# A change to a kernel

A Trainium2 kernel in raw Bass. Each change is traced through the code before it is run; then its result is given, and at the end why.

## The inputs

From the reference program:

~~~python
D_MODEL = 1024
BATCH = 1
SEQ = 256
DEPTH = 2
N_EVEN = (DEPTH + 1) // 2
N_ODD = DEPTH // 2
N_SUB = 3
RMS_EPS = 1e-6
FFN_RES = 0.5
D_FF = ((8 * D_MODEL // 3 + 127) // 128) * 128
POOL_WINDOWS = (2, 4, 8, 16)
POOL_GROUPS = len(POOL_WINDOWS)
POOL_DIM = D_MODEL // 2
POOL_GROUP_DIM = POOL_DIM // POOL_GROUPS
D_SSM = D_MODEL
SSD_HEADDIM = 64
SSD_HEADS = D_SSM // SSD_HEADDIM
SSD_GROUPS = 2
D_STATE = 128
CONV_K = 4
CONV_DIM = D_SSM + 2 * SSD_GROUPS * D_STATE
SSD_CHUNK = 128
IN_AB = POOL_DIM + D_SSM + CONV_DIM + SSD_HEADS
OUT_AB = POOL_DIM + D_SSM
MLA_HEADS = 16
QK_NOPE = 64
QK_ROPE = 32
V_DIM = 64
Q_LORA = 768
KV_LORA = 256
IN_MLA = Q_LORA + KV_LORA + QK_ROPE
ROPE_THETA = 10000.0
Q_BLOCK = 128
DEPTH_2 = 1
MEM_LEN = 256
HEAD_DIM = 64
N_HEADS = D_MODEL // HEAD_DIM
N_KV_GROUPS = 4
HEADS_PER_GROUP = N_HEADS // N_KV_GROUPS
CMP_BLOCK = 32
CMP_STRIDE = 16
SEL_BLOCK = 64
SEL_TOP_N = 16
WINDOW = 512
SEL_Q_CHUNK = 16
CONV_CH = D_MODEL
CONV_WIDTH = 31
def setup_inputs(seed=0):
    out = dict(first_inputs(seed))
    for name, value in second_inputs(seed + 1).items():
        if name != "x":
            out[name + "_2"] = value
    return out
def setup_inputs(seed=0):
    import zlib
    import numpy as np
    out = dict(_drawn_inputs(seed))
    spreads = {}
    factors = {'pool_scale': 6.117,
     'ssd_conv_b': 7.591,
     'ssd_d': 8.0,
     'ssd_norm_g': 4.305,
     'mla_q_norm_g': 8.0,
     'mla_kv_norm_g': 8.0,
     'norm_mix_g_2': 6.385,
     'conv_dw_b_2': 11.392,
     'conv_ln_g_2': 23.351,
     'conv_ln_b_2': 21.917,
     'cmp_pos_2': 3.568,
     'norm_x_g_2': 168.146,
     'norm_ffn_g_2': 11.502,
     'final_norm_g_2': 22.836}
    for name, (base, spread) in spreads.items():
        noise = np.random.default_rng([zlib.crc32(name.encode()), seed]).standard_normal(out[name].shape)
        drawn = base * np.exp(spread * noise) if base else spread * noise
        out[name] = __import__('jax').numpy.asarray(drawn.astype(out[name].dtype))
    for name, factor in factors.items():
        out[name] = (out[name] * factor).astype(out[name].dtype)
    return out
~~~

## The kernel

This version passes the check below. Parts that the changes do not touch are left out, as marked.

~~~python
from contextlib import ExitStack
import math
import numpy as np
import concourse.bass as bass
from concourse import mybir
F32 = mybir.dt.float32
F32R = mybir.dt.float32r
I32 = mybir.dt.int32
ALU = mybir.AluOpType
ACT = mybir.ActivationFunctionType
AX = mybir.AxisListType.X
P = 128
D = 1024
L = 256
QT = L // P
KT = D // P
FF = 2816
FT = FF // P
FG = FT // 2
# ... lines 20 to 22 left out
RING = 6
MODC = 512
N_MOD = 2 * 9 * D // MODC
HEADS = 16
N_CMP = (L - 32) // 16 + 1
COLS = [("c", 8), ("mod_b", 144), ("norm_g", 48), ("pool_scale", 4), ("conv_w", 48), ("conv_b", 12),
# ... lines 29 to 40 left out
COL, NCOL = offsets(COLS)
# ... lines 42 to 49 left out
def build(nc, a):
    n_stream = N_BLOCKS
    ctx = ExitStack()
    with ctx:
# ... lines 54 to 73 left out
        cols = sb("cols", [P, NCOL])
        small = sb("small", [P, NSML])
        cst = sb("cst", [P, NCST])
        modc = sb("modc", [P, 144])
# ... lines 78 to 82 left out
        same_lane = sb("same_lane", [P, 4, 32])
        mod_lanes, mod_sum = sb("mod_lanes", [P, 16]), sb("mod_sum", [P, 4])
# ... lines 85 to 90 left out
        ps = [ctx.enter_context(nc.psum_tensor(f"ps{i}", [P, 512], F32)) for i in range(8)]
        gate_dram = nc.dram_tensor("gate_scratch", [6, D], F32, kind="Internal").ap()
        u_dram = nc.dram_tensor("u_scratch", [HEADS, P, 384], F32, kind="Internal").ap()
        def col(name, i=0, n=1):
            return cols[:, COL[name][0] + i:COL[name][0] + i + n]
        def cs(name, lo=0, hi=None, rows=P):
            s, e = CST[name]
            return cst[0:rows, s + lo:(e if hi is None else s + hi)]
        def sm(name, lo=0, hi=None, rows=slice(0, P)):
# ... lines 100 to 111 left out
        V, A, T, G = Count("vector_steps"), Count("scalar_steps"), Count("tensor_steps"), Count("pool_steps")
# ... lines 113 to 122 left out
        mod_cols, mod_added = sem("mod_columns"), sem("mod_added")
        mod_swapped, mod_summed, mod_gathered = sem("mod_blocks_swapped"), sem("mod_lanes_summed"), sem("mod_lanes_gathered")
        mod_taken = sem("mod_sum_taken")
# ... lines 126 to 128 left out
        block = ctx.enter_context(nc.Block())
        E, VE, TE, GE = nc.scalar, nc.vector, nc.tensor, nc.gpsimd
        blocks = {"pe": 0, "hi": 0, "lo": 0}
# ... lines 132 to 150 left out
            def _(act):
                split_hi(act, h)
# ... lines 153 to 156 left out
                def _(dve):
                    split_lo(dve, h)
# ... lines 159 to 165 left out
                def _(dve):
                    split_lo(dve, h)
# ... lines 168 to 221 left out
        def _(pool):
# ... lines 223 to 235 left out
            GE.tensor_tensor(same_lane[:, :, :], lanes[0], lanes[1], ALU.add).then_inc(G.sem, G.up())
            for g in (2, 3):
                pool.wait_ge(G.sem, G.n)
                GE.tensor_tensor(same_lane[:, :, :], same_lane[:, :, :], lanes[g], ALU.add).then_inc(G.sem, G.up())
            pool.wait_ge(mod_landed[1][1], 16)
            pool.dma_start(small[:, :], a["small"]).then_inc(small_in.sem, small_in.up(16))
        PRE = 4
# ... lines 243 to 262 left out
        def mod_products(dve, c, ks, turns=PRE, first=False):
            for k in ks:
# ... lines 265 to 269 left out
                if k == 0:
                    if not first:
                        dve.wait_ge(mod_cols, turns)
                        if not isinstance(c, int) or c > turns:
                            dve.wait_ge(mod_swapped, c - turns)
# ... lines 275 to 279 left out
        def mod_turn(pe, c, first=False, place=0):
            pe.wait_ge(mod_step, c * 8 + 8)
            if not first:
                pe.wait_ge(mod_added, c)
            total = modp_first[c] if first else modp
            for j in range(4):
                at, wide = (32 * (4 * c + j), 32) if first else (place + 64 * j, 64)
                last = TE.matmul(ps[7][:, at:at + wide], total[:, j * P:(j + 1) * P], cs("ones", 0, wide), start=True, stop=True)
            last.then_inc(mod_cols, 1)
        def mod_fold(dve, c, turns):
            n = c - turns
            dve.wait_ge(mod_step, c * 8 + 8)
            VE.transpose(mod_swap, modp).then_inc(mod_swapped, 1)
            dve.wait_ge(mod_swapped, n + 1)
# ... lines 294 to 313 stand in the diff
            pool.wait_ge(mod_taken, n + 1)
            sl = slice(c * 4, c * 4 + 4) if isinstance(c, int) else bass.ds(c * 4, 4)
# ... lines 316 to 328 stand in the diff
                for half in range(2):
                    mod_load(act, half, c)
            act.wait_ge(first_in.sem, first_in.n)
            E.activation(cact[:, :], col("c", 0, 8), ACT.Silu).then_inc(A.sem, A.up())
# ... lines 333 to 357 left out
        def normalize(src, dst, src_ready, landed_first=None, scale_after=0):
            pooled = {}
            halves = (slice(0, 512), slice(512, 1024))
            for q in range(QT):
                @block.scalar
                def _(act):
# ... lines 364 to 366 left out
                    for f, fs in enumerate(halves):
                        act.wait_ge(V.sem, src_ready[q, f])
# ... lines 369 to 379 left out
            def _(dve):
# ... lines 381 to 387 left out
                for q in range(QT):
                    dve.wait_ge(G.sem, pooled[q])
                    for f, fs in enumerate(halves):
                        VE.tensor_scalar(dst(q)[:, fs], src(q)[:, fs], st[:, 16 + q:17 + q], None, ALU.mult).then_inc(V.sem, V.up())
# ... lines 392 to 404 left out
        def _(act):
            split_hi(act, 2)
        @block.vector
        def _(dve):
            for c in range(2, PRE):
                mod_products(dve, c, range(KT), first=True)
            split_lo(dve, 2)
        bias_at = bias_products()
        @block.tensor
        def _(pe):
# ... lines 415 to 421 left out
            mod_turn(pe, 3, first=True)
        @block.vector
        def _(dve):
            dve.wait_ge(mod_cols, PRE)
            VE.tensor_tensor(modc[:, 0:4 * PRE], ps[7][:, :].rearrange("p (a b) -> p a b", b=32)[:, :, 0], col("mod_b", 0, 4 * PRE), ALU.add).then_inc(mod_added, PRE)
        @block.scalar
        def _(act):
            for half in range(2):
# ... lines 430 to 437 stand in the diff
                fs = slice(f * 512, (f + 1) * 512)
                @block.scalar
                def _(act):
                    act.wait_ge(V.sem, ready[q, f])
                    if (q, f) == (0, 0):
                        act.wait_ge(A.sem, start)
                    E.activation(junk[:, 2 * q + f, :], src(q)[:, fs], ACT.Square, scale=1.0 / 32,
# ... lines 445 to 460 left out
            def _(act):
                act.wait_ge(G.sem, rooted[0])
                E.activation(rstd_diag[:, 0, :], ident, ACT.Copy, scale=st[:, 16:17]).then_inc(A.sem, A.up())
# ... lines 464 to 473 stand in the diff
                VE.tensor_scalar(rstd_diag[:, 1, :], ident, st[:, 17:18], None, ALU.mult).then_inc(V.sem, V.up())
            diag_at[1] = (V.n, A.n)
            return diag_at
        x_ready = {}
# ... lines 478 to 491 stand in the diff
            elif segs and segs[0] == (0, D):
                src = dst
            elif segs:
# ... lines 495 to 517 left out
                def _(dve):
                    dve.wait_ge(G.sem, G.n)
                    for q in range(QT):
                        for s, (b, e) in enumerate(segs):
                            i = q * n + s
                            VE.tensor_scalar(dst(q)[:, b:e], src(q)[:, b:e], st[:, 16 + i:17 + i], None, ALU.mult).then_inc(V.sem, V.up())
                        for f in range(2):
                            src_ready[q, f] = V.n
                src = dst
# ... lines 527 to 532 left out
            def in_bank(kt):
                if by_tokens:
                    place = in_bank_of[kt]
                else:
                    place = 4 + kt if kt < 4 else 6 + kt % 2
                return ps[place][:, 0:L]
            in_bank_of = (4, 5, 0, 1, 6, 7, 2, 3) if early == 4 else (2, 4, 0, 1, 6, 7, 5, 3)
            def transpose_tile(kt, qs):
                @block.tensor
                def _(pe):
                    if kt == 0 and qs[0] == 0:
                        keep_busy(ps[4], busy)
# ... lines 545 to 552 stand in the diff
                        pe.wait_ge(V.sem, added[(0, 1) if in_bank_of[kt] not in (2, 3) else (1, in_bank_of[kt] - 2)])
                    prior = kt - 2
# ... lines 555 to 559 left out
                    for q in qs:
                        if by_tokens:
                            pe.wait_ge(V.sem, diag_at[q][0])
                            pe.wait_ge(A.sem, diag_at[q][1])
                        else:
                            pe.wait_ge(V.sem, src_ready[q, kt // 4])
# ... lines 566 to 619 left out
                def _(dve):
                    dve.wait_ge(A.sem, hi_step[kt])
                    VE.tensor_tensor(lo2, src2, hi2.bitcast(F32), ALU.subtract).then_inc(V.sem, V.up())
                kt_ready[kt0 + kt] = kt_ready[kt0 + kt + 1] = (V.n, hi_step[kt])
# ... lines 624 to 639 stand in the diff
                for k in (kt, kt + 1):
# ... lines 641 to 649 left out
        def split_T(src, kt, n):
            @block.scalar
            def _(act):
# ... lines 653 to 655 left out
                E.activation(t_hi[:, kt:kt + n, :].rearrange("p a b -> p (a b)"), src, ACT.Copy).then_inc(A.sem, A.up())
            @block.vector
            def _(dve):
                dve.wait_ge(A.sem, A.n)
                VE.tensor_tensor(t_lo[:, kt:kt + n, :].rearrange("p a b -> p (a b)"), src,
                                   t_hi[:, kt:kt + n, :].rearrange("p a b -> p (a b)").bitcast(F32), ALU.subtract).then_inc(V.sem, V.up())
# ... lines 662 to 664 left out
        def gate_row(kind):
# ... lines 666 to 669 left out
            def _(pool):
                pool.wait_ge(mod_added, min(N_MOD, kind[0] // 4 + 2))
                pool.wait_ge(V.sem, V.n)
                GE.tensor_scalar(gcol[:, :], modc[:, kind[0]:kind[0] + 8], float(kind[1]), None, ALU.mult).then_inc(G.sem, G.up())
# ... lines 674 to 682 left out
        def rows_product(n_kt, width, kt0=0, kind=None, put_off=False, chained=False, tile_of=None):
# ... lines 684 to 691 left out
            h0 = blocks["pe"]
            hv_of[0] = hv
            for group in groups:
                blocks["pe"] += len(group)
                @block.tensor
                def _(pe):
# ... lines 698 to 702 left out
                    for q in range(QT):
                        qs = slice(q * P, (q + 1) * P)
# ... lines 705 to 734 left out
        def narrow_product(n, bank, ahead=0):
# ... lines 736 to 789 left out
        def columns_product(n_tiles, evac, chained=False, shift=0, tile_of=None, early_tiles=0, after=None):
            fresh = turned["at"] == (V.n, A.n)
            tile = tile_of or (lambda k: k)
            for pair in range(n_tiles // 2):
# ... lines 794 to 837 left out
                if after is not None:
                    after(pair, 1)
        def mod_first(c, place_free=False, halves=(0, 1)):
            @block.scalar
            def _(act):
                if not place_free:
                    act.wait_ge(V.sem, V.n)
                    act.wait_ge(T.sem, T.n)
# ... lines 846 to 861 stand in the diff
                split = KT // 2 if first and fresh else 0
                for k in range(split):
                    pe.wait_ge(V.sem, kt_ready[k][0])
                    pe.wait_ge(A.sem, kt_ready[k][1])
                    for j in (0, 2):
                        if k == 0:
                            pe.wait_ge(lo_done, h0 + j + 1)
                            if call > 0:
# ... lines 870 to 874 left out
                for t in range(2):
                    for which in range(2):
                        j = 2 * t + which
                        if not split or which == 1:
                            pe.wait_ge(lo_done, h0 + j + 1 + RING * i)
# ... lines 880 to 899 left out
                if last_body:
                    for q in range(QT):
                        qs = slice(q * P, (q + 1) * P)
                        for f, t in ((0, 0), (1, 0), (0, 1), (1, 1)) if q == 0 else ((0, 0), (0, 1), (1, 0), (1, 1)):
                            j = 4 + t
                            if q == 0 and f == 0:
                                pe.wait_ge(lo_done, h0 + j + 1 + RING * i)
# ... lines 907 to 916 left out
                for t in range(2):
# ... lines 918 to 920 left out
                    for q in range(QT):
                        qs = slice(q * P, (q + 1) * P)
# ... lines 923 to 950 left out
            def act_body(act, i, static, mod, more, owes):
                for t in range(2):
                    if wide and not (static and i == 0):
                        act.wait_ge(used, h0 + 2 * t + 1 + RING * i)
# ... lines 955 to 958 left out
                        act.wait_ge(used, h0 + 2 * t + 2 + RING * i)
# ... lines 960 to 967 left out
                    act.wait_ge(used, h0 + 2 * t + 2 + RING * i)
# ... lines 969 to 977 left out
            def wide_dve_body(dve, i, static):
                for t in range(2):
                    ga, gb = ps[4 + t], ps[6 + t]
                    dve.wait_ge(used, h0 + 2 * t + 1 + RING * i)
# ... lines 982 to 984 left out
                    dve.wait_ge(used, h0 + 2 * t + 2 + RING * i)
# ... lines 986 to 993 left out
                    if t == 1 and static and i == FG - 1 and residual is not None:
                        lo_owed.append(h0 + 3 + RING * (i + 1))
                    else:
                        lo_next(dve, i, 2 * t + 1, static)
                if not (static and i == FG - 1):
                    lo_next(dve, i, 4, static)
                    lo_next(dve, i, 5, static)
            def dve_body(dve, i, static, mod):
                if wide and not (static and i == 0):
# ... lines 1003 to 1011 stand in the diff
                    if mod is not None and t == 0 and not opening:
                        mod_products(dve, mod, range(4 * t + 2, 4 * t + 4), turns)
# ... lines 1014 to 1019 left out
                    if opening and t == 1:
# ... lines 1021 to 1046 stand in the diff
                        pe.wait_ge(V.sem, V0)
# ... lines 1048 to 1064 stand in the diff
                        with dve.Fori(lo, hi) as i:
                            dve_body(dve, i, False, mod_of(i))
                    else:
                        dve_body(dve, lo, True, mod_of(lo))
                if owing:
                    @block.gpsimd
# ... lines 1071 to 1109 stand in the diff
            for q in range(QT):
                for f in range(2):
                    @block.vector
                    def _(dve):
# ... lines 1114 to 1121 left out
                        if kind is not None:
# ... lines 1123 to 1126 left out
                            dve.wait_ge(V.sem, V.n)
                            VE.tensor_tensor(x[:, q, fs], x[:, q, fs], product[:, f, :], ALU.add).then_inc(V.sem, V.up())
# ... lines 1129 to 1135 stand in the diff
                before = A.n
                def gain_and_scale():
                    @block.vector
                    def _(dve):
# ... lines 1140 to 1142 left out
                        dve.wait_ge(mod_added, (max(sh, sc) + 8) // 4)
                        VE.scalar_tensor_tensor(out=sg[:, :], in0=modc[:, sc:sc + 8], scalar=1.0, in1=gain(0, 8),
                                                  op0=ALU.add, op1=ALU.mult).then_inc(V.sem, V.up())
# ... lines 1146 to 1152 stand in the diff
        def mod_at(layer, which):
            return layer * 72 + which * 8
        owed[0] = RING - 3
# ... lines 1156 to 1163 stand in the diff
        zT = ar(7268, KT, L)
# ... lines 1165 to 1169 left out
        state = ar(14984, D)
# ... lines 1171 to 1176 stand in the diff
            pool.wait_ge(T.sem, T.n)
# ... lines 1178 to 1180 left out
        gate_row((mod_at(0, 5), 1.0))
# ... lines 1182 to 1198 left out
            def _(act):
                act.wait_ge(V.sem, V.n)
                E.activation(dte, dtu, ACT.Exp).then_inc(A.sem, A.up())
                E.activation(alog, rowv[:, 16:32], ACT.Exp).then_inc(A.sem, A.up())
            @block.vector
            def _(dve):
                dve.wait_ge(A.sem, A.n)
                VE.tensor_scalar(dtu, dte, 1.0, None, ALU.add).then_inc(V.sem, V.up())
            @block.scalar
            def _(act):
                act.wait_ge(V.sem, V.n)
                E.activation(dtv, dtu, ACT.Ln).then_inc(A.sem, A.up())
# ... lines 1211 to 1260 left out
            def _(act):
                act.wait_ge(V.sem, tapped[pair])
                E.activation(xc[:, 2 * pair:2 * pair + 2, :], xc[:, 2 * pair:2 * pair + 2, :], ACT.Silu).then_inc(A.sem, A.up())
# ... lines 1264 to 1301 left out
            def _(act):
                act.wait_ge(V.sem, small_at["sums"])
                E.activation(dend, dend, ACT.Exp).then_inc(A.sem, A.up())
# ... lines 1305 to 1315 left out
            def _(act):
                act.wait_ge(T.sem, at)
                E.activation(btok[:, :, :].rearrange("p a b -> p (a b)"), ps[6][:, 0:2 * P], ACT.Copy).then_inc(A.sem, A.up())
# ... lines 1319 to 1344 left out
            def _(dve):
                dve.wait_ge(T.sem, at - 1)
                dve.wait_ge(A.sem, narrow_at)
                VE.tensor_copy(cbt, ps[7][:, :]).then_inc(V.sem, V.up())
            small_at["cb"] = V.n
            @block.scalar
            def _(act):
                act.wait_ge(T.sem, at)
                for g in range(2):
                    E.activation(state[:, g * 512:(g + 1) * 512], ps[2 + g][:, :], ACT.Copy).then_inc(A.sem, A.up())
# ... lines 1355 to 1357 left out
        for pair in range(8):
            bank = ps[4 + pair % 2]
            for half in range(2):
                h = blocks["pe"]
                blocks["pe"] += 1
                sl = h % RING
                @block.tensor
                def _(pe):
# ... lines 1366 to 1368 left out
                    for k in range(begun[0] if (pair, half) == (0, 0) else 0, KT):
# ... lines 1370 to 1373 left out
                        last = triple(bank[:, half * L:(half + 1) * L], t_hi[:, k, :], t_lo[:, k, :],
                                      w_hi[:, sl, ws], w_lo[:, sl, ws], True, k == 0, k == KT - 1)
# ... lines 1376 to 1379 left out
            if pair == 0:
                @block.tensor
                def _(pe):
                    pe.wait_ge(A.sem, narrow_at)
                    for q in range(QT):
                        last = TE.transpose(ps[7][:, q * 16:(q + 1) * 16], tmp[0:16, 0, q * P:(q + 1) * P], ident[0:16, 0:16])
                    last.then_inc(T.sem, T.up())
                step_sizes()
# ... lines 1388 to 1400 left out
        def _(act):
            act.dma_start(u_dram, u_keep[:, :].unsqueeze(1)
                          .to_broadcast([HEADS, P, 384])).then_inc(scratch.sem, scratch.up(16))
# ... lines 1404 to 1427 left out
        def z_half():
# ... lines 1429 to 1435 left out
            sl = h % RING
# ... lines 1437 to 1462 left out
        def place(n):
# ... lines 1464 to 1562 left out
            def _(act):
                act.wait_ge(V.sem, gated_at[quad])
                E.activation(zT[:, two, :], xc[:, two, :], ACT.Square).then_inc(A.sem, A.up())
# ... lines 1566 to 1616 left out
        wide, root = st[:, 52:56], st[:, 56:60]
        y_hi = {}
        def group_sums():
# ... lines 1620 to 1632 left out
            def _(dve):
                dve.wait_ge(T.sem, at)
                VE.tensor_scalar(wide, ps[7][:, :].rearrange("p (a b) -> p a b", b=P)[:, :, 0], 1.0 / 512, EPS, ALU.mult,
                                 ALU.add).then_inc(V.sem, V.up())
            at = V.n
            @block.gpsimd
            def _(pool):
                pool.wait_ge(V.sem, at)
                GE.tensor_tensor(root, wide, st[:, 60:61].to_broadcast([P, 4]), ALU.pow).then_inc(G.sem, G.up())
# ... lines 1642 to 1672 left out
                def _(dve):
                    dve.wait_ge(A.sem, y_hi[quad])
                    VE.tensor_tensor(t_lo[:, two, :], xc[:, two, :], t_hi[:, two, :].bitcast(F32), ALU.subtract).then_inc(V.sem, V.up())
                for k in (2 * quad, 2 * quad + 1):
                    kt_ready[k] = (V.n, y_hi[quad])
        between = [0]
        def beside():
            between[0] += 1
            if between[0] == 1:
                group_sums()
# ... lines 1683 to 1702 stand in the diff
        kf = ar(5120, QT, 1536)
# ... lines 1704 to 1711 left out
        rt = [ar(13520 + 256 * k, 256) for k in range(4)]
# ... lines 1713 to 1718 stand in the diff
            dve.wait_ge(A.sem, entered)
# ... lines 1720 to 1747 left out
        def _(act):
            act.wait_ge(V.sem, angles_at)
            E.activation(sinr, ang, ACT.Sin).then_inc(A.sem, A.up())
            E.activation(cosr, rnd, ACT.Sin).then_inc(A.sem, A.up())
        turns_at = A.n
        def rope(dve, src, q, heads, out1, out2):
            def wide(v):
# ... lines 1755 to 1757 left out
            VE.tensor_tensor(t[0], x1, wide(cosr), ALU.mult).then_inc(V.sem, V.up())
            VE.tensor_tensor(t[1], x2, wide(sinr), ALU.mult).then_inc(V.sem, V.up())
            VE.tensor_tensor(t[2], x2, wide(cosr), ALU.mult).then_inc(V.sem, V.up())
            VE.tensor_tensor(t[3], x1, wide(sinr), ALU.mult).then_inc(V.sem, V.up())
# ... lines 1762 to 1783 left out
            def _(act):
                act.wait_ge(used, done)
                E.activation(squared[:, i, :], ps[4 + i][:, :], ACT.Square).then_inc(A.sem, A.up())
# ... lines 1787 to 1789 left out
        def token_sums(pairs, bank, at, read=0):
# ... lines 1791 to 1804 left out
            def _(pool):
                pool.wait_ge(V.sem, at)
                GE.tensor_tensor(root, mean, st[:, 60:61].to_broadcast([P, 2]), ALU.pow).then_inc(G.sem, G.up())
# ... lines 1808 to 1818 left out
            def _(act):
                act.wait_ge(T.sem, at)
                E.activation(rows, bank, ACT.Copy).then_inc(A.sem, A.up())
            return A.n
        def scale_pair(i, rows, rows_at, slot):
            done = blocks["pe"]
            @block.vector
            def _(dve):
                dve.wait_ge(A.sem, rows_at)
                for t in range(2):
                    gain = col("kv_norm", t) if i == 0 else col("q_norm", 2 * i - 2 + t)
# ... lines 1830 to 1833 left out
            def _(act):
                act.wait_ge(V.sem, scaled)
                act.wait_ge(used, tiles_used[0] if i else done)
                E.activation(t_hi[:, slot:slot + 2, :].rearrange("p a b -> p (a b)"), latent[:, i, :], ACT.Copy).then_inc(A.sem, A.up())
# ... lines 1838 to 1860 left out
        def _(dve):
            dve.wait_ge(T.sem, kv_sums)
            VE.tensor_scalar(kv_mean, sums_of(ps[1], 0), 1.0 / 256, EPS, ALU.mult, ALU.add).then_inc(V.sem, V.up())
# ... lines 1864 to 1887 left out
        def _(pe):
            pe.wait_ge(V.sem, kt_ready[8][0])
        early_sums = token_sums((1, 2), ps[4], 0)
        @block.vector
        def _(dve):
            dve.wait_ge(T.sem, early_sums)
            VE.tensor_scalar(q_early, sums_of(ps[4], 0), 1.0 / 768, EPS, ALU.mult, ALU.add).then_inc(V.sem, V.up())
# ... lines 1895 to 1899 left out
        def kv_unit(part, q, f, last_unit):
            h = blocks["pe"]
            qs, fs = slice(q * P, (q + 1) * P), slice(f * 512, (f + 1) * 512)
# ... lines 1903 to 1922 left out
            def keep():
                @block.scalar
                def _(act):
# ... lines 1926 to 1929 left out
                    src = ps[2 * q + f][:, :].rearrange("p (h d) -> p h d", d=P)
                    h0 = 8 * part + 4 * f
# ... lines 1932 to 1967 left out
            def _(dve):
                dve.wait_ge(A.sem, kept)
                q3 = qm[:, q, :].rearrange("p (h d) -> p h d", d=96)
                rope(dve, q3[:, lo:hi, 64:96], q, hi - lo, q3[:, lo:hi, 64:80], q3[:, lo:hi, 80:96])
# ... lines 1972 to 1987 left out
        def q_unit(q, part, last_unit):
            h = blocks["pe"]
            qs = slice(q * P, (q + 1) * P)
# ... lines 1991 to 2033 left out
            def _(act):
                act.wait_ge(T.sem, prepped[h])
                E.activation(qk[0:96, h % 2, :], ps[4][0:96, :], ACT.Copy).then_inc(A.sem, A.up())
# ... lines 2037 to 2051 left out
        def softmax(h):
            sl = weights[h % 3]
            nm, sums = st[:, 20 + 4 * (h % 2):22 + 4 * (h % 2)], st[:, 32 + 2 * (h % 4):34 + 2 * (h % 4)]
# ... lines 2055 to 2069 left out
        def weigh(h):
            sl = weights[h % 3]
            sums, rinv = st[:, 32 + 2 * (h % 4):34 + 2 * (h % 4)], st[:, 40 + 2 * (h % 4):42 + 2 * (h % 4)]
# ... lines 2073 to 2080 left out
        def turn_weights(h):
            sl = weights[h % 3]
# ... lines 2083 to 2091 left out
            def _(act):
                act.wait_ge(T.sem, turned_p[h])
                E.activation(tmp[:, h % 2, 0:384], ps[6][:, 0:384], ACT.Copy).then_inc(A.sem, A.up())
# ... lines 2095 to 2111 left out
            def _(act):
                act.wait_ge(T.sem, valued[j])
                act.wait_ge(used, done)
                E.activation(t_hi[:, slot, :], ps[7][:, 0:L], ACT.Copy).then_inc(A.sem, A.up())
            hi_at = A.n
            @block.vector
            def _(dve):
                dve.wait_ge(A.sem, hi_at)
                VE.tensor_tensor(t_lo[:, slot, :], ps[7][:, 0:L], t_hi[:, slot, :].bitcast(F32), ALU.subtract).then_inc(V.sem, V.up())
            mixed[j] = V.n
            kt_ready[slot] = (V.n, hi_at)
        def out_unit(k, q, parts=(0, 1)):
            h = blocks["pe"]
            s, slot, qs = h % RING, mixed_slot[k], slice(q * P, (q + 1) * P)
# ... lines 2126 to 2174 left out
        add_residual((mod_at(1, 5), 1.0))
        norm_x(lambda k, n: col("norm_g", 40 + k, n), (mod_at(1, 6), mod_at(1, 7)), busy=12)
        first_gain = ar(0, D)
        def load_gain(dst, gain):
            @block.gpsimd
            def _(pool):
                pool.wait_ge(V.sem, V.n)
                pool.wait_ge(A.sem, A.n)
                pool.wait_ge(T.sem, T.n)
# ... lines 2184 to 2190 stand in the diff
                def _(act):
# ... lines 2192 to 2249 left out
        narrow_product(48, ps[2], ahead=4)
# ... lines 2251 to 2279 left out
            def _(dve):
                dve.wait_ge(A.sem, A.n)
                VE.tensor_tensor(cin[:, pair, 30:286], bank[:, 0:L], s, ALU.mult).then_inc(V.sem, V.up())
# ... lines 2283 to 2309 left out
        def _(pool):
            pool.wait_ge(V.sem, V.n)
            pool.wait_ge(A.sem, A.n)
            GE.memset(act_s[:, :, :], 0.0).then_inc(G.sem, G.up())
        def evac_cmp_in(pair, bank):
# ... lines 2315 to 2317 left out
            def _(act):
                act.wait_ge(T.sem, T.n)
                act.wait_ge(used, blocks["pe"])
                for half in range(2):
                    src = b3[64 * half:64 * half + 64]
# ... lines 2323 to 2353 left out
        for kind in range(2):
            src, zk = cmp_in[kind], zc_of[kind]
# ... lines 2356 to 2410 left out
        def fill_half():
# ... lines 2412 to 2420 left out
            sl = h % RING
# ... lines 2422 to 2455 left out
                def _(act):
                    split_hi(act, ahead)
# ... lines 2458 to 2463 left out
                def _(dve):
                    split_lo(dve, ahead)
        @block.tensor
        def _(pe):
            keep_busy(ps[6], 7)
            pe.wait_ge(A.sem, kcmp_at[0])
# ... lines 2470 to 2505 left out
        def _(act):
            act.wait_ge(V.sem, V.n)
            E.activation(pn, pn, ACT.Exp).then_inc(A.sem, A.up())
# ... lines 2509 to 2631 left out
            def _(act):
                act.wait_ge(T.sem, turned_n[n])
                E.activation(tmp[:, n % 2, 0:3 * P], ps[4 + n % 2][:, 0:3 * P], ACT.Copy).then_inc(A.sem, A.up())
# ... lines 2635 to 2656 left out
            def _(act):
                act.wait_ge(T.sem, pv_done[4 * pr + 3])
                E.activation(qT[:, pr, :], ps[6 + pr % 2][:, 0:L], ACT.Copy).then_inc(A.sem, A.up())
# ... lines 2660 to 2676 left out
            def _(dve):
                dve.wait_ge(T.sem, sums_done[0])
                VE.tensor_scalar(mean, sum_bank(0)[:, 0:L], 1.0 / D, None, ALU.mult).then_inc(V.sem, V.up())
# ... lines 2680 to 2690 left out
            def _(act):
                act.wait_ge(V.sem, at)
                E.activation(by_pair(square, pr), by_pair(cv, pr), ACT.Square).then_inc(A.sem, A.up())
# ... lines 2694 to 2707 left out
            def _(dve):
                dve.wait_ge(T.sem, at)
                VE.tensor_scalar(wide, sum_bank(1)[:, 0:QT * P].rearrange("p (a b) -> p a b", b=P)[:, :, 0], 1.0 / D, EPS, ALU.mult, ALU.add).then_inc(V.sem, V.up())
# ... lines 2711 to 2713 left out
            def _(pool):
                pool.wait_ge(V.sem, at)
                GE.tensor_tensor(root, wide, st[:, 60:62], ALU.pow).then_inc(G.sem, G.up())
# ... lines 2717 to 2731 left out
            def _(dve):
                dve.wait_ge(T.sem, at)
                VE.tensor_copy(rstd, bank[:, L:2 * L]).then_inc(V.sem, V.up())
# ... lines 2735 to 2786 left out
            def _(act):
                act.wait_ge(A.sem, exp_done[N_PASS - 1])
                E.activation(st[:, 20:21], st[:, 20:21], ACT.Silu).then_inc(A.sem, A.up())
# ... lines 2790 to 2824 left out
                def _(act):
                    E.activation(by_pair(v, pr), by_pair(v, pr), ACT.Sigmoid).then_inc(A.sem, A.up())
                if v is gattn:
                    @block.vector
                    def _(dve):
                        dve.wait_ge(A.sem, A.n)
                        VE.tensor_tensor(by_pair(gattn, pr), by_pair(gattn, pr), by_pair(qT, pr), ALU.mult).then_inc(V.sem, V.up())
# ... lines 2832 to 2875 left out
                def _(dve):
                    dve.wait_ge(A.sem, y_hi[pr])
                    VE.tensor_tensor(t_lo[:, to, :], gattn[:, two, :], t_hi[:, to, :].bitcast(F32), ALU.subtract).then_inc(V.sem, V.up())
# ... lines 2879 to 2908 left out
        def _(pe):
            pe.wait_ge(later.sem, later.n)
# ... lines 2911 to 2994 left out
        def x_scores(h):
# ... lines 2996 to 3007 left out
            nm, sums, rinv = (st[:, at + 2 * (h % 2):at + 2 * (h % 2) + 2] for at in (20, 32, 40))
# ... lines 3009 to 3046 left out
            def _(act):
                act.wait_ge(T.sem, x_turned[h])
                E.activation(tmp[:, h % 2, :], ps[7][:, :], ACT.Copy).then_inc(A.sem, A.up())
# ... lines 3050 to 3088 left out
        def x_out(ks):
            h0 = blocks["pe"]
            blocks["pe"] += len(ks)
            @block.tensor
            def _(pe):
                for q in range(QT):
                    qs = slice(q * P, (q + 1) * P)
# ... lines 3096 to 3098 left out
                    for f in range(2):
                        fs = slice(f * 512, (f + 1) * 512)
                        for i, k in enumerate(ks):
                            slot, s = x_slot(k), (h0 + i) % RING
                            if (q, f) == (0, 0):
                                pe.wait_ge(lo_done, h0 + i + 1)
# ... lines 3105 to 3128 left out
        hv_of[0] = 2
# ... lines 3130 to 3136 stand in the diff
            for q in range(QT):
# ... lines 3138 to 3142 left out
_NAMES = ("x c positions mod_w mod_b norm_g ffn_w13 ffn_w2 ab_w_in pool_w pool_scale ssd_conv_w ssd_conv_b "
# ... lines 3144 to 3238 left out
def kernel(**inputs):
# ... lines 3240 to 3242 left out
    mod = i["mod_w"].reshape(2, 2, 4, P, 18, MODC).transpose(0, 4, 1, 3, 2, 5).reshape(N_MOD, 2, P, 4 * MODC)
# ... lines 3244 to 3258 left out
~~~

## The check

Each version is built for the chip and then run in the instruction-level simulator with its race detector on. The run must end, and the outputs must be finite and agree with the reference within bounds. A version can fail by a data race, a semaphore race, a deadlock, NaN or inf, wrong values, a read of memory that it has not written, or a refusal by the build. The simulator fills memory that was never written with NaN and refuses most reads of bytes that still belong to an earlier tile.

## Change 1, to the kernel above

~~~diff
--- before.py
+++ after.py
@@ -294,20 +294,20 @@
             if not isinstance(n, int) or n:
                 dve.wait_ge(mod_gathered, n)
             VE.tensor_reduce(mod_lanes[:, :], mod_swap.rearrange("p (b r) -> p b r", r=32), AX, ALU.add).then_inc(mod_summed, 1)
-        def mod_gather(pe, c, turns):
+        def mod_gather(pe, c, turns, place=0):
             n = c - turns
             pe.wait_ge(mod_summed, n + 1)
             pe.wait_ge(mod_added, c)
-            TE.matmul(ps[7][:, 0:16], same_lane[:, :, :].rearrange("p a b -> p (a b)"), mod_lanes[:, :],
+            TE.matmul(ps[7][:, place:place + 16], same_lane[:, :, :].rearrange("p a b -> p (a b)"), mod_lanes[:, :],
                       start=True, stop=True).then_inc(mod_gathered, 1)
-        def mod_take(act, c, turns):
+        def mod_take(act, c, turns, place=0):
             n = c - turns
             act.wait_ge(mod_gathered, n + 1)
             if not isinstance(n, int) or n:
                 act.wait_ge(mod_added, c)
             for g in range(4):
                 rows = slice(32 * g, 32 * g + 32)
-                last = E.activation(mod_sum[rows, :], ps[7][rows, g:16:4], ACT.Copy)
+                last = E.activation(mod_sum[rows, :], ps[7][rows, place + g:place + 16:4], ACT.Copy)
             last.then_inc(mod_taken, 1)
         def mod_place(pool, c, turns):
             n = c - turns
@@ -316,13 +316,16 @@
             bl = slice(COL["mod_b"][0] + c * 4, COL["mod_b"][0] + c * 4 + 4) if isinstance(c, int) \
                 else bass.ds(c * 4 + COL["mod_b"][0], 4)
             GE.tensor_tensor(modc[:, sl], mod_sum[:, :], cols[:, bl], ALU.add).then_inc(mod_added, 1)
-        def mod_add(dve, c, turns, place=0):
-            dve.wait_ge(mod_cols, turns + 1)
-            sl = slice(c * 4, c * 4 + 4) if isinstance(c, int) else bass.ds(c * 4, 4)
-            bl = slice(COL["mod_b"][0] + c * 4, COL["mod_b"][0] + c * 4 + 4) if isinstance(c, int) \
-                else bass.ds(c * 4 + COL["mod_b"][0], 4)
-            sums = ps[7][:, place:place + 256].rearrange("p (a b) -> p a b", b=64)[:, :, 0]
-            VE.tensor_tensor(modc[:, sl], sums, cols[:, bl], ALU.add).then_inc(mod_added, 1)
+        def mod_finish(c, place):
+            @block.tensor
+            def _(pe):
+                mod_gather(pe, c, PRE, place)
+            @block.scalar
+            def _(act):
+                mod_take(act, c, PRE, place)
+            @block.gpsimd
+            def _(pool):
+                mod_place(pool, c, PRE)
         @block.scalar
         def _(act):
             for c in range(3):
@@ -430,8 +433,7 @@
                 mod_load(act, half, PRE, extra=8 * PRE)
         rstd_diag = ar(XN - 256, QT, P)
         junk = ar(XN, 2 * QT, 512)
-        turns_at = {PRE + FG - 1: PRE, PRE + FG: PRE + 1, PRE + 2 * FG: PRE + 2}
-        def squares(src, ready, late_mod=None):
+        def squares(src, ready):
             pooled, rooted, diag_at = {}, {}, {}
             start = A.n
             def square(q, f):
@@ -464,10 +466,6 @@
             diag_at[0] = (ready[0, 1], A.n)
             square(1, 1)
             root(1)
-            if late_mod is not None:
-                @block.vector
-                def _(dve):
-                    mod_products(dve, late_mod, (6, 7), turns_at[late_mod])
             @block.vector
             def _(dve):
                 dve.wait_ge(G.sem, rooted[1])
@@ -478,14 +476,14 @@
         kt_ready = {}
         turned = {"at": (0, 0)}
         def turn(src, n_kt, segs=None, scale=None, shift=None, kt0=0, dst=None, ready=None, done=False, mods_before=0, early=4,
-                 columns=None, late_mod=None, late_load=False, busy=0,
+                 columns=None, busy=0,
                  after_squares=None):
             src_ready = ready or {(q, f): V.n for q in range(QT) for f in range(2)}
             by_tokens = bool(segs) and segs[0] == (0, D) and not done
             entry = (V.n, A.n)
             if by_tokens:
                 added = dict(src_ready)
-                diag_at = squares(src, src_ready, late_mod)
+                diag_at = squares(src, src_ready)
                 if after_squares is not None:
                     after_squares()
                     kept_before = A.n
@@ -545,8 +543,6 @@
                         pe.wait_ge(A.sem, entry[1])
                     if after_squares is not None and in_bank_of[kt] == 5 and qs[0] == 0:
                         pe.wait_ge(A.sem, kept_before)
-                    if late_mod is not None and kt == 5 and qs[0] == 1:
-                        pe.wait_ge(mod_added, late_mod + 1)
                     if mods_before and kt == (5 if by_tokens else 3) and qs[0] == 0:
                         pe.wait_ge(mod_added, mods_before)
                     if by_tokens and qs[0] == 0:
@@ -624,16 +620,6 @@
             if by_tokens:
                 for kt in range(n_kt):
                     transpose_tile(kt, (0,))
-                if late_mod is not None:
-                    @block.tensor
-                    def _(pe):
-                        pe.wait_ge(V.sem, added[QT - 1, 1])
-                        mod_turn(pe, late_mod, place=L)
-                    @block.vector
-                    def _(dve):
-                        mod_add(dve, late_mod, turns_at[late_mod], place=L)
-                    if late_load:
-                        mod_first(late_mod + 1, place_free=True, halves=(1,))
             if columns is not None:
                 columns_at = columns()
             for kt in range(0, n_kt, 2):
@@ -846,16 +832,15 @@
                     act.wait_ge(used, blocks["pe"])
                 for half in halves:
                     mod_load(act, half, c)
-        def ffn(call, n_mod, mod0, residual, next_mod=None):
+        def ffn(call, mod_bodies, mod0, residual, load_on=False):
             h0 = blocks["pe"]
             assert blocks["hi"] == h0 + RING
             hb = 2 * FG * call
             A0, V0 = A.n, V.n
             fresh = turned["at"] == (V.n, A.n)
-            late_mod = n_mod == FG
-            wide = n_mod == 0
+            wide = not mod_bodies
             sb0 = 2 * (FG - 1) * (call - 3)
-            turns = (PRE, PRE + 2, PRE + 3, None, None)[call]
+            turns = PRE
             def slot(j):
                 return (h0 + j) % RING
             def pe_body(pe, i, first, last_body, owes):
@@ -1003,9 +988,9 @@
                     wide_dve_body(dve, i, static)
                     return
                 opening = static and i == 0
+                late = static and i == FG - 1
                 for t in range(2):
-                    closing = t == 1 and static and i == FG - 1
-                    if mod is not None and not opening and not closing:
+                    if mod is not None and not opening:
                         mod_products(dve, mod, range(4 * t, 4 * t + 2), turns)
                     if not (opening and t == 1):
                         lo_next(dve, i, 2 * t, static)
@@ -1021,26 +1006,30 @@
                         lo_next(dve, i, 2, static)
                     if mod is not None and opening:
                         mod_products(dve, mod, range(4 * t, 4 * t + 4), turns)
-                    if mod is not None and closing:
-                        mod_products(dve, mod, range(4 * t, 4 * t + 2), turns)
-                    elif mod is not None and t == 1 and not opening:
+                    if mod is not None and t == 1 and not opening:
                         mod_products(dve, mod, range(4 * t + 2, 4 * t + 4), turns)
                     if t == 1 and static and i == FG - 1 and residual is not None:
                         lo_owed.append(h0 + 3 + RING * (i + 1))
                     else:
                         lo_next(dve, i, 2 * t + 1, static)
-                late = static and i == FG - 1
                 if not late:
                     lo_next(dve, i, 4, static)
-                if mod is not None and not (late and late_mod):
+                if mod is not None:
                     mod_fold(dve, mod, turns)
                 if not late:
                     lo_next(dve, i, 5, static)
+            def with_mod(i):
+                return i - mod_bodies[0] + mod0
             def owed_of(i):
-                return i + mod0 - 1
-            def emit(lo, hi, mod_of):
+                return with_mod(i) - 1
+            def emit(lo, hi):
                 loop = hi - lo > 1
-                owing = 0 < lo and n_mod and lo <= n_mod
+                mod = mod_bodies and lo >= mod_bodies[0]
+                owing = mod_bodies and lo > mod_bodies[0] or call == 2 and lo == 0
+                def mod_of(i):
+                    return with_mod(i) if mod else None
+                def owed_by(i):
+                    return None if not owing else mod0 - 1 if lo == 0 else owed_of(i)
                 @block.tensor
                 def _(pe):
                     if lo == 0 and not fresh:
@@ -1048,17 +1037,17 @@
                         pe.wait_ge(A.sem, A0)
                     if loop:
                         with pe.Fori(lo, hi) as i:
-                            pe_body(pe, i, False, False, owed_of(i) if owing else None)
+                            pe_body(pe, i, False, False, owed_by(i))
                     else:
-                        pe_body(pe, lo, lo == 0, lo == FG - 1, owed_of(lo) if owing else None)
+                        pe_body(pe, lo, lo == 0, lo == FG - 1, owed_by(lo))
                 @block.scalar
                 def _(act):
                     if loop:
                         with act.Fori(lo, hi) as i:
-                            act_body(act, i, False, mod_of(i), True, owed_of(i) if owing else None)
+                            act_body(act, i, False, mod_of(i), True, owed_by(i))
                     else:
                         m = mod_of(lo)
-                        act_body(act, lo, True, m, m is not None and lo + 1 < n_mod, owed_of(lo) if owing else None)
+                        act_body(act, lo, True, m, m is not None and (lo + 1 < FG or load_on), owed_by(lo))
                 @block.vector
                 def _(dve):
                     if loop:
@@ -1071,39 +1060,21 @@
                     def _(pool):
                         if loop:
                             with pool.Fori(lo, hi) as i:
-                                mod_place(pool, owed_of(i), turns)
+                                mod_place(pool, owed_by(i), turns)
                         else:
-                            mod_place(pool, owed_of(lo), turns)
-            def with_mod(i):
-                return i + mod0
-            def no_mod(i):
-                return None
-            if n_mod:
-                blocks["hi"] = h0 + RING
-                emit(0, 1, with_mod)
-                if n_mod == FG:
-                    emit(1, FG - 1, with_mod)
-                    if residual is not None:
-                        gate_row(residual)
-                    emit(FG - 1, FG, with_mod)
-                else:
-                    emit(1, n_mod - 1, with_mod)
-                    emit(n_mod - 1, n_mod, with_mod)
-                    for i in range(n_mod, FG):
-                        if i == FG - 1 and residual is not None:
-                            gate_row(residual)
-                        emit(i, i + 1, no_mod)
-            else:
-                emit(0, 1, no_mod)
-                emit(1, FG - 1, no_mod)
-                if residual is not None:
-                    gate_row(residual)
-                emit(FG - 1, FG, no_mod)
+                            mod_place(pool, owed_by(lo), turns)
+            loop_at = 2 if mod_bodies and mod_bodies[0] else 1
+            for i in range(loop_at):
+                if i == 0 and mod_bodies:
+                    blocks["hi"] = h0 + RING
+                emit(i, i + 1)
+            emit(loop_at, FG - 1)
+            if residual is not None:
+                gate_row(residual)
+            emit(FG - 1, FG)
             blocks["pe"] = h0 + FG * RING
             blocks["hi"] = min(n_stream, h0 + FG * RING + RING - 2)
             owed[0] = 2
-            if next_mod is not None:
-                mod_first(next_mod, place_free=True, halves=(0,) if late_mod else (0, 1))
             add_residual(residual)
         acc_step = {}
         def add_residual(kind):
@@ -1129,7 +1100,7 @@
                         else:
                             VE.tensor_tensor(x[:, q, fs], x[:, q, fs], ps[2 * q + f][:, :], ALU.add).then_inc(V.sem, V.up())
                         x_ready[q, f] = V.n
-        def norm_x(gain, mods=None, ready=None, mods_before=0, early=4, late_mod=None, late_load=False, busy=0,
+        def norm_x(gain, mods=None, ready=None, mods_before=0, early=4, busy=0,
                    after_squares=None):
             if mods is not None:
                 sh, sc = mods
@@ -1146,7 +1117,7 @@
                     return V.n
                 turn(lambda q: x[:, q, :], KT, [(0, D)], lambda k: sg[:, k:k + 1], lambda k: modc[:, sh + k:sh + k + 1],
                      dst=lambda q: ar(XN, QT, D)[:, q, :], ready=ready or dict(x_ready), done=ready is not None,
-                     mods_before=mods_before, early=early, columns=gain_and_scale, late_mod=late_mod, late_load=late_load, busy=busy)
+                     mods_before=mods_before, early=early, columns=gain_and_scale, busy=busy)
             else:
                 turn(lambda q: x[:, q, :], KT, [(0, D)], lambda k: gain(k, 1), None,
                      dst=lambda q: ar(XN, QT, D)[:, q, :], ready=dict(x_ready), early=early, busy=busy, after_squares=after_squares)
@@ -1156,8 +1127,8 @@
         norm_x(lambda k, n: col("norm_g", k, n), (mod_at(0, 0), mod_at(0, 1)), ready=first_norm, mods_before=PRE)
         bias_keep(bias_at)
         turned["at"] = (V.n, A.n)
-        ffn(0, FG, PRE, (mod_at(0, 2), 0.5))
-        norm_x(lambda k, n: col("norm_g", 8 + k, n), (mod_at(0, 3), mod_at(0, 4)), early=2, late_mod=PRE + FG - 1, busy=7)
+        ffn(0, range(FG), PRE, (mod_at(0, 2), 0.5))
+        norm_x(lambda k, n: col("norm_g", 8 + k, n), (mod_at(0, 3), mod_at(0, 4)), early=2, busy=7)
         xb = ar(0, 12, 259)
         xc = ar(3108, 12, L)
         up = ar(6180, 4, 272)
@@ -1171,6 +1142,7 @@
         btok = ar(16008, 2, P)
         dcol = ar(16264, KT)
         narrow_product(16, ps[2], ahead=4)
+        mod_finish(PRE + FG - 1, L)
         narrow_at, dt_read = A.n, [0]
         @block.gpsimd
         def _(pool):
@@ -1683,20 +1655,24 @@
             if between[0] == 2:
                 group_scale()
                 mod_first(PRE + FG)
-            if between[0] in (7, 8, 9):
+            if between[0] in (6, 7, 8, 9):
                 @block.vector
                 def _(dve):
-                    mod_products(dve, PRE + FG, range(2 * between[0] - 14, 2 * between[0] - 12), turns_at[PRE + FG])
+                    mod_products(dve, PRE + FG, range(2 * between[0] - 12, 2 * between[0] - 10), PRE)
+                    if between[0] == 9:
+                        mod_fold(dve, PRE + FG, PRE)
+            if between[0] == 10:
+                mod_finish(PRE + FG, 0)
         turned["at"] = (V.n, A.n)
         meanwhile.append(beside)
         rows_product(12, D, kind=(mod_at(0, 5), 1.0), put_off=True, tile_of=lambda k: 8 + k if k < 4 else k - 4)
         meanwhile.clear()
-        mod_first(PRE + FG + 1, place_free=True, halves=(0,))
+        mod_first(PRE + FG + 1, place_free=True)
         add_residual((mod_at(0, 5), 1.0))
-        norm_x(lambda k, n: col("norm_g", 16 + k, n), (mod_at(0, 6), mod_at(0, 7)), late_mod=PRE + FG, late_load=True, busy=4)
-        ffn(1, FG, PRE + FG + 1, (mod_at(0, 8), 0.5), next_mod=PRE + 2 * FG + 1)
-        norm_x(lambda k, n: col("norm_g", 24 + k, n), (mod_at(1, 0), mod_at(1, 1)), late_mod=PRE + 2 * FG, late_load=True, busy=7)
-        ffn(2, N_MOD - PRE - 2 * FG - 1, PRE + 2 * FG + 1, (mod_at(1, 2), 0.5))
+        norm_x(lambda k, n: col("norm_g", 16 + k, n), (mod_at(0, 6), mod_at(0, 7)), busy=4)
+        ffn(1, range(1, FG), PRE + FG + 1, (mod_at(0, 8), 0.5), load_on=True)
+        norm_x(lambda k, n: col("norm_g", 24 + k, n), (mod_at(1, 0), mod_at(1, 1)), busy=7)
+        ffn(2, range(1, FG), PRE + 2 * FG, (mod_at(1, 2), 0.5))
         norm_x(lambda k, n: col("norm_g", 32 + k, n), (mod_at(1, 3), mod_at(1, 4)), early=2, busy=7)
         squared = ar(0, 4, 512)
         qm = ar(2048, QT, 1536)
@@ -1713,6 +1689,7 @@
         kv_mean, kv_root, q_early, q_mean, q_root = (st[:, 48 + 2 * k:50 + 2 * k] for k in range(5))
         entered = A.n
         narrow_product(32, ps[2], ahead=4)
+        mod_finish(N_MOD - 1, L)
         narrow_at = A.n
         @block.vector
         def _(dve):
@@ -2184,7 +2161,7 @@
                 pool.wait_ge(used, blocks["pe"])
                 pool.dma_start(dst, a[gain][0:1, :].to_broadcast([P, D])).then_inc(later.sem, later.up(16))
         load_gain(first_gain, "g_first")
-        ffn(3, 0, 0, (mod_at(1, 8), 0.5))
+        ffn(3, (), 0, (mod_at(1, 8), 0.5))
         def norm_rows(row):
             for q in range(QT):
                 @block.scalar
@@ -3130,7 +3107,7 @@
         add_residual(None)
         norm_x(lambda k, n: col("nffn", k, n))
         load_gain(grow[:, :], "g_last")
-        ffn(4, 0, 0, None)
+        ffn(4, (), 0, None)
         norm_rows(grow)
         @block.sync
         def _(sp):
~~~

### Trace

1. The hunks, in order.
 - `mod_gather`, `mod_take`: gain `place`, an offset in `ps[7]`.
 - `mod_add` goes. `mod_finish(c, place)` emits gather on PE, take on ScalarE, place on Pool, with `PRE`.
 - `turns_at` and `late_mod` leave `squares`, `turn` and `norm_x`. With them go `pe.wait_ge(mod_added, late_mod + 1)`, the late `mod_turn`, and the late `mod_first`.
 - `ffn`: takes `mod_bodies` and `load_on`; `turns = PRE` always. The late body does all eight products and folds.
 - `emit`: `with_mod`, `owed_of`, `owed_by`; call 2 body 0 owes a chunk. The loop starts at 2 when `mod_bodies[0]` is 1.
 - Callers: `mod_finish(14, L)`, `mod_finish(15, 0)` at `beside` 10, `mod_finish(35, L)`; chunk 15 products at `beside` 6 to 9; `mod_first(16)` loads both halves.

2. Chunk arithmetic. `N_MOD` = 2*9*1024/512 = 36, `PRE` = 4, `FG` = 11. Call 0: `with_mod(i)` = i+4, so chunks 4..14. Chunk 15 goes through `beside`. Call 1: i-1+16 for i = 1..10, chunks 16..25. Call 2: i-1+26, chunks 26..35. Every chunk occurs exactly once.

3. Placement. Call 0: bodies 1..10 place 4..13; `mod_finish` places 14, then 15. Call 1: `lo > 1` holds for the loop (lo = 2) and body 10, so 16..24. Call 2: body 0 gives `mod0 - 1` = 25; body 1 owes nothing; bodies 2..10 place 26..34; the last finish places 35. Placement is consecutive, so `mod_added` equals c just before chunk c, as `pe.wait_ge(mod_added, c)` needs. Calls 3 and 4 pass `()`, which makes `mod` and `owing` falsy.

4. Counters. All chunks from 4 on now fold, so n = c-4 counts folds. `mod_cols` stops at 4, reached by four `mod_turn` calls, and products wait for `turns` = 4. Chunk 16 waits `mod_swapped` 12, supplied by folds 4..15. Chunk 26's fold waits `mod_gathered` 22, supplied by call 2 body 0. The first loop trip of call 0 has i = 1, c = 4, n = 0: the waits are `mod_summed` 1 and `mod_added` 4, both reachable.

5. Columns. With `place` = 256 the take reads `256+g:272:4`, four elements for g = 0..3, the last being 259, 263, 267, 271. The gather writes 256:272. The take's shape agrees with `mod_sum[rows, :]`, which is four wide, and row starts are multiples of 32.

6. Consumers of `modc`. Norm (0,3),(0,4) needs (32+8)/4 = 10; 14 are placed. Norm (0,6),(0,7) needs 16; chunk 15 makes 16. Gate 64 needs 18 while the loop of call 1 places through 23. Norm (1,0),(1,1) needs 22, with 25 placed. Gate 88 needs 24. Norm (1,3),(1,4) needs 28, with 35. Gate 136 needs 36, met after chunk 35. No consumer starves. Gate waits sit on Pool, which also places, but each required place comes earlier in Pool's queue.

7. Loads. Call 0 body 10: `more` is false, and chunk 15 comes from `mod_first` at `beside` 2. Chunk 16 comes from `mod_first(..., place_free=True)`; call 1 body 0 has no mod and loads nothing. Body 10 of call 1 has `load_on`, so it loads 26, and call 2 body 1 reads it. The guards inside `mod_load` are left out.

8. Late body. Products are 0,1 then 2,3 at t = 0, then 4,5 and 6,7 at t = 1: eight steps, matching `mod_step` c*8+8. The fold waits for the previous gather, which PE owes in the same body. This is the ordinary loop-body order. Chunk 15: `2*6-12` = 0 through `2*9-10` = 8, again eight.

9. Do the next norm's transposes into `ps[7]` (kt = 5) race the last take of an FFN? The removed wait covered only the late chunk. Pool's `mod_place` waits `mod_taken`; later in Pool's queue come the root operations raising `rooted`; `act.wait_ge(G.sem, rooted[0])` precedes the diagonal; PE waits `diag_at`. The chain orders the take before the transpose. The same chain covers take 15.

10. Call 2 body 0 gathers 25 into `ps[7][:, 0:16]`, where kt = 5 was turned. The place of `owes` in `pe_body` is left out. If it follows a full K pass, all `kt_ready` waits have passed and that bank has been read out. This cannot be closed further.

11. `mod_finish(14, L)` follows `narrow_product(16, ps[2], ...)`, whose result needs all eight turned tiles, so `ps[7]` has been read by then. Next on that bank: `TE.transpose(ps[7][:, q * 16:(q + 1) * 16], ...)` after pair 0, waiting `A.sem` at `narrow_at`. `mod_take` raises `mod_taken`, not `A`, and follows the narrow evacuation, so this wait does not cover it. Is there a collision? Bytes 0:32 and 256:272 are disjoint, but the Trainium skill's PSUM page says any two engines on one bank and quadrant at once collide. Pair 0 puts 36 fp32-width matmuls between gather and transpose, while the take is four small ScalarE copies ready right after the gather. Overlap is unlikely, yet no printed wait excludes it; waits around the pair's blocks are partly left out.

12. `mod_finish(35, L)`: the latent pairs use `ps[4 + i]`, so pair 3 rewrites 256:272 in `ps[7]`. Its blocks are seven and eight past the narrow block, so with `RING` = 6 their high halves are split by ScalarE behind the take, and `lo_done` carries that to PE. This rests on the split order, which is left out, but the ring depth supports it.

13. `mod_finish(15, 0)` writes over columns that `group_sums` used. VectorE read them at `beside` 1, and `mod_summed` 12 comes from VectorE's fold at `beside` 9; the take waits `mod_gathered` 12. `beside` must be called ten times: `rows_product` has 12 tiles, and the call spacing is left out. `mod_lanes`, `mod_sum` and `same_lane` are separate `sb` tensors, alive there. `mod_swap`'s storage is left out.

14. Weighing. Counts, placement and loads close with exact numbers, and no deadlock cycle or starved wait appears. The riskiest access is the take at 256:272 beside the step transposes on the same bank: disjoint bytes and a long stretch of matmuls between, but no printed wait. A data race there is the leading failure. Since the overlap is improbable in time and no bytes meet, a pass is the more likely forecast.

Verdict before the run: it passes the check (chance of passing: 66 in 100).

### Result

The version failed with a data race.

~~~text
PsumBankConflict: PSUM bank conflict (core 0): PE WRITE(ps7) and the earlier Activation READ(ps7) both use PSUM bank 7, partitions 0-31, and nothing orders them: the earlier instruction is Activation instruction #215 and engine PE is only synchronized with Activation instructions through #214.
Prior Instruction I-2058 : ACT Activation wait:S[mod_added]>=14 out=[dt.float32@mod_sum_set:[[4, 32], [1, 4]]] in=[dt.float32@ps7_set+256:[[512, 32], [4, 4]], 0, 1, 0] func=ActivationFunctionType.Copy 
Current Instruction I-2143 :  PE Matmult wait:S[scalar_steps]>=27 out=[dt.float32@ps7_set:[[512, 128], [1, 16]]] in=[dt.float32@cst_set:[[913, 16], [1, 16]], dt.float32@tmp_set:[[1024, 16], [1, 128]]] start_tensor_calc=True stop_tensor_calc=True is_transpose=True tile_size=(32, 128) tile_position=(0, 0) 
~~~

## Trying a fix

Step 11 found it: Activation #215 is the first copy of chunk 14's take (`mod_added` >= 14, column 256); the PE transpose into `ps[7]` has no wait covering it. Repair: wait for `mod_taken` 11 there. Chunk 35's finish gets a like wait, likely needed before later bank-7 writes.

~~~diff
--- before.py
+++ after.py
@@ -1354,4 +1354,5 @@
                 def _(pe):
                     pe.wait_ge(A.sem, narrow_at)
+                    pe.wait_ge(mod_taken, FG)
                     for q in range(QT):
                         last = TE.transpose(ps[7][:, q * 16:(q + 1) * 16], tmp[0:16, 0, q * P:(q + 1) * P], ident[0:16, 0:16])
@@ -1691,4 +1692,7 @@
         narrow_product(32, ps[2], ahead=4)
         mod_finish(N_MOD - 1, L)
+        @block.tensor
+        def _(pe):
+            pe.wait_ge(mod_taken, N_MOD - PRE)
         narrow_at = A.n
         @block.vector
~~~

Chunks 4 to 14 make 11 takes, so `mod_taken` 11 covers all four copies; take 15 needs a later PE gather, so its increment is ordered after the wait. The wait for 32 follows the last gather and needs only earlier ScalarE work, so no cycle appears. What remains is a second conflict that the first hid, such as chunk 15's take at `beside` 10 or chunk 25's gather in call 2 body 0, whose surroundings are left out. Chance of passing: 72 in 100.

The patched version passed the check.

The run confirms that the version passes with both waits; it was not run on a chip. `mod_taken` 11 cures the race. The wait for 32 was a guess at left-out lines, is not proven needed, and holds PE until the last take. "needs only earlier ScalarE work" is false: `mod_take` also waits `mod_gathered` 32 from PE and `mod_added` 35, whose last increment comes from Pool.

## Why change 1 failed

The rule that decides is the one on the Trainium skill's PSUM page: two engines are kept apart by bank and quadrant, not by address. Before the change, chunk 14 went through `mod_turn` and `mod_add`, and `pe.wait_ge(mod_added, late_mod + 1)` closed its use of the bank during the norm. On a chip, an actual overlap raises `PSUM_COLLISION`, and a colliding read mostly gets wrong data; how often these two would overlap was not tried.

The trace in hindsight. Step 11 found the very pair and the missing wait, and named it correctly: the take "raises `mod_taken`, not `A`". Step 14 then forecast a pass because "the overlap is improbable in time and no bytes meet". Neither excuse counts: the check runs a race detector that asks for an order, and step 11 itself cited the rule that disjoint columns of one bank and quadrant still collide. It should have taken the printed waits as the verdict.

Step 11 also called columns 0:32 and 256:272 "bytes"; they are fp32 columns.

Steps 10 and 12 named further accesses to bank 7 left partly open. The patched version leaves the gather of chunk 25 as it was, and the run reports nothing there. It adds a wait behind the take of chunk 35, so the run does not test step 12's argument by `lo_done`. The recounted chunk, fold and gate numbers of steps 2 to 6 hold.

To carry over. When a change gives an engine a new PSUM access, check that each access by another engine to the same bank and quadrant, reads included, is ordered before or after it by a wait or a chain of waits, even if the columns are disjoint and much work lies between. A wait on the engine's other counter covers its instructions only up to the counted one that the value names, and a read issued after that one is not covered.
